# A change to a kernel

A Trainium2 kernel in Tile. Each change is traced through the code before it is run; then its result is given, and at the end why.

## The inputs

From the reference program:

~~~python
D_MODEL = 1024
BATCH = 1
SEQ = 1024
DEPTH = 1
D_MIX = D_MODEL
D_RWKV = D_MIX // 2
D_CONV = D_MIX - D_RWKV
HEAD_DIM = 64
N_RWKV_HEADS = D_RWKV // HEAD_DIM
N_CONV_GROUPS = D_CONV // HEAD_DIM
W_LORA = 32
A_LORA = 32
V_LORA = 32
G_LORA = 96
CONV_WIDTH = 31
FFN_CONV_WIDTH = 3
D_FF = 2816
GLU_COLS = 2 * D_CONV
RWKV_COLS = 3 * D_RWKV + W_LORA + A_LORA + G_LORA
COLS_FIRST = GLU_COLS + RWKV_COLS
COLS_REST = COLS_FIRST + V_LORA
RMS_EPS = 1e-6
LN_EPS = 1e-5
GN_EPS = 64e-5
kernel_name = "rwkv7_conformer_hymba_convffn_trunk"
_drawn_inputs = setup_inputs
def setup_inputs(seed: int = 0) -> dict:
    key = jax.random.key(seed)
    ks = iter(jax.random.split(key, 40))
    f32 = jnp.float32
    def nrm(shape, scale):
        return jax.random.normal(next(ks), shape, f32) * scale
    def unif(shape, lo, hi):
        return jax.random.uniform(next(ks), shape, f32, lo, hi)
    L, Lr = DEPTH, DEPTH - 1
    return {
        "x": nrm((BATCH, SEQ, D_MODEL), 1.0),
        "w_in_first": nrm((D_MODEL, COLS_FIRST), D_MODEL ** -0.5),
        "mu_first": unif((RWKV_COLS,), 0.0, 1.0),
        "w_in_rest": nrm((Lr, D_MODEL, COLS_REST), D_MODEL ** -0.5),
        "mu_rest": unif((Lr, RWKV_COLS + V_LORA), 0.0, 1.0),
        "vres_v0": nrm((Lr, D_RWKV), 0.5),
        "vres_up": nrm((Lr, V_LORA, D_RWKV), 0.1),
        "decay_w0": unif((L, D_RWKV), -6.0, 1.0),
        "decay_up": nrm((L, W_LORA, D_RWKV), 0.1),
        "iclr_a0": nrm((L, D_RWKV), 0.5),
        "iclr_up": nrm((L, A_LORA, D_RWKV), 0.1),
        "gate_up": nrm((L, G_LORA, D_RWKV), G_LORA ** -0.5),
        "k_k": 0.85 + nrm((L, D_RWKV), 0.05),
        "k_a": 1.0 + nrm((L, D_RWKV), 0.05),
        "r_k": nrm((L, N_RWKV_HEADS, HEAD_DIM), 0.1),
        "lnx_g": 1.0 + nrm((L, D_RWKV), 0.05),
        "lnx_b": nrm((L, D_RWKV), 0.01),
        "cconv_w": nrm((L, CONV_WIDTH, D_CONV), CONV_WIDTH ** -0.5),
        "cconv_b": nrm((L, D_CONV), 0.01),
        "cln_g": 1.0 + nrm((L, D_CONV), 0.05),
        "cln_b": nrm((L, D_CONV), 0.01),
        "w_out": nrm((L, D_MIX, D_MODEL), D_MIX ** -0.5),
        "norm_pre_mix": 1.0 + nrm((L, D_MODEL), 0.05),
        "norm_post_mix": 1.0 + nrm((L, D_MODEL), 0.05),
        "norm_pre_ffn": 1.0 + nrm((L, D_MODEL), 0.05),
        "norm_post_ffn": 1.0 + nrm((L, D_MODEL), 0.05),
        "ffn_up": nrm((L, D_MODEL, 2 * D_FF), D_MODEL ** -0.5),
        "ffn_conv_w": nrm((L, FFN_CONV_WIDTH, 2 * D_FF), FFN_CONV_WIDTH ** -0.5),
        "ffn_conv_b": nrm((L, 2 * D_FF), 0.01),
        "ffn_down": nrm((L, D_FF, D_MODEL), D_FF ** -0.5),
    }
def setup_inputs(seed=0):
    import zlib
    import numpy as np
    out = dict(_drawn_inputs(seed))
    spreads = {}
    factors = {'decay_up': 3.732, 'lnx_b': 8.0, 'cconv_b': 4.803, 'cln_b': 8.0, 'ffn_conv_b': 7.022}
    for name, (base, spread) in spreads.items():
        noise = np.random.default_rng([zlib.crc32(name.encode()), seed]).standard_normal(out[name].shape)
        drawn = base * np.exp(spread * noise) if base else spread * noise
        out[name] = __import__('jax').numpy.asarray(drawn.astype(out[name].dtype))
    for name, factor in factors.items():
        out[name] = (out[name] * factor).astype(out[name].dtype)
    return out
~~~

## The kernel

This version passes the check below. Parts that the changes do not touch are left out, as marked.

~~~python
import math
from contextlib import ExitStack, contextmanager
from itertools import islice
from types import SimpleNamespace
import numpy as np
import concourse.bacc as bacc
import concourse.bass as bass
import concourse.mybir as mybir
import concourse.tile as tile
from concourse.bass_utils import run_bass_kernel_spmd
F32 = mybir.dt.float32
F32R = mybir.dt.float32r
BF16 = mybir.dt.bfloat16
AF = mybir.ActivationFunctionType
ALU = mybir.AluOpType
AX = mybir.AxisListType
PSUM = bass.MemoryType.PSUM
DRAM = bass.MemoryType.DRAM
P = 128
SEQ = 1024
D = 1024
KT = D // P
HALF = 512
QUARTER = 256
CH = 64
NCH = QUARTER // CH
NH = 8
D_RWKV = 512
D_CONV = 512
W_LORA = 32
A_LORA = 32
G_LORA = 96
CONV_W = 31
D_FF = 2816
FT = D_FF // P
GLU = 2 * D_CONV
RMS_EPS = 1e-6
LN_EPS = 1e-5
GN_EPS = 64e-5
DECAY = math.exp(-0.5)
BUFS = {"v": 2, "gd": 1, "pt": 6, "kk": 1, "l8": 5, "ca": 6, "ck": 6, "r": 2,
        "mixr": 1, "co": 4, "po": 1, "c": 4, "t2": 2}
EARLY, EVERY = 8, 3
PRIO = {"first": -1000, "top": 100000, "rwkv": 1000, "norm": 200000, "conv": 300000, "proj": 400000}
PARAMS = [
    ("mu_r", 4), ("mu_k", 4), ("mu_v", 4), ("mu_wa", 1), ("mu_g", 1),
    ("k_k", 4), ("k_a", 4), ("r_k", 4), ("lnx_g", 4), ("lnx_b", 4),
    ("w0", 4), ("a0", 4), ("cb", 4), ("cln_g", 4), ("cln_b", 4),
    ("pre_mix", 8), ("pre_ffn", 8), ("cw", 4 * CONV_W),
    ("fw", 3 * 2 * FT), ("fb", 2 * FT),
]
POFF = {}
_o = 0
for _n, _c in PARAMS:
    POFF[_n] = _o
    _o += _c
NPAR = _o
CONSTS = [("ident", 128), ("blk", 128), ("mask", 65), ("scan", 256)]
COFF = {}
# ... lines 60 to 63 left out
NCONST = _o
def constants():
    c = np.zeros((P, NCONST), np.float32)
    def put(name, v):
        c[:, COFF[name][0]:COFF[name][1]] = v
    i = np.arange(P)
    put("ident", np.eye(P))
    put("blk", (i[:, None] // 64) == (i[None, :] // 64))
    put("mask", (i[:, None] % CH) <= np.arange(-1, CH)[None, :])
    put("scan", (np.arange(QUARTER) % CH != 0)[None, :])
    return c
class Trunk:
    def __init__(self, ctx, tc, a):
        self.ctx, self.tc, self.nc, self.a = ctx, tc, tc.nc, a
        self.at = dict(PRIO)
        self.n = 0
    def nm(self, s):
        self.n += 1
        return f"{s}_{self.n}"
    @contextmanager
    def stream(self, name):
        old, self.tc.cur_priority = self.tc.cur_priority, self.at[name]
        yield
        self.at[name], self.tc.cur_priority = self.tc.cur_priority, old
    def bank(self, tag="pb"):
        return self.psum.tile([P, 512], F32, tag=tag, bufs=self.banks[tag], name=self.nm(tag))
    def tl(self, tag, shape, dt=F32):
        return self.mix.tile(shape, dt, tag=tag, bufs=BUFS[tag], name=self.nm(tag))
    def par(self, name, j, n=P):
        c = POFF[name] + j
        return self.params[:n, c:c + 1]
    def con(self, name):
        return self.const[:, COFF[name][0]:COFF[name][1]]
    def mm(self, out, lhsT, rhs, start=True, stop=True, skip=False):
        return self.nc.tensor.matmul(out, lhsT, rhs, start=start, stop=stop, skip_group_check=skip)
    def after(self, i, first):
        self.tc.add_manual_dep(
            i.ins, first.ins.name,
            mybir.DependencyInfo(mybir.DependencyClass.NoSync, mybir.DependencyReason.DATA),
            reason="the bank's first matmul clears it")
    def chain(self, ins):
        for a, b in zip(ins, ins[1:]):
            self.after(b, a)
    def transpose(self, out, in_, n=P):
        self.nc.tensor.transpose(out, in_, self.con("ident")[:n, :n])
    def rstd(self, out, ssum, scale, eps, tag="var"):
        n = out.shape[1]
        v = self.small.tile([P, 8], F32, tag=tag, bufs=2, name=self.nm("var"))
        self.nc.vector.tensor_scalar(v[:, :n], ssum, scale, eps, ALU.mult, ALU.add)
        self.nc.gpsimd.tensor_tensor(out, v[:, :n], self.mhalf[:, :n], ALU.pow)
    def split(self, hi, lo, src, pool=False):
        eng = self.nc.gpsimd if pool else self.nc.vector
        return self.nc.scalar.copy(hi, src), eng.tensor_tensor(lo, src, hi.bitcast(F32), ALU.subtract)
    def weight(self, src, shape, held=False):
        with self.tc.high_priority():
            raw = self.wp.tile(shape, F32, tag="wr", bufs=3, name=self.nm("wr"))
            self.nc.sync.dma_start(raw, src)
            if held:
                hi, lo = (self.hp.tile(shape, F32R, tag="h", name=self.nm("w")) for _ in range(2))
            else:
                hi, lo = (self.wp.tile(shape, F32R, tag=t, bufs=2, name=self.nm(t)) for t in ("wh", "wl"))
            self.split(hi, lo, raw, True)
        return hi, lo
    def setup(self):
        nc, tc, ctx, a = self.nc, self.tc, self.ctx, self.a
        pool = lambda name, **kw: ctx.enter_context(tc.tile_pool(name=name, bufs=1, **kw))
        self.cp = pool("const")
        self.small = ctx.enter_context(tc.tile_pool(name="small", bufs=4))
        self.wp = ctx.enter_context(tc.tile_pool(name="wp", bufs=1))
        self.hp = ctx.enter_context(tc.tile_pool(name="hp", bufs=2 * KT))
        self.dp = pool("dram", space=DRAM)
        self.rowp = pool("rowp")
        cp = self.cp
        self.params = cp.tile([P, NPAR], F32, name="params")
        self.const = cp.tile([P, NCONST], F32, name="const")
        with self.stream("first"):
            nc.sync.dma_start(self.const[:, :P], a["consts"][:, :P])
        nc.sync.dma_start(self.params, a["params"])
        nc.sync.dma_start(self.const[:, P:], a["consts"][:, P:])
        self.mhalf = cp.tile([P, 8], F32, name="mhalf")
        nc.gpsimd.memset(self.mhalf, -0.5)
        self.mixd = self.dp.tile([SEQ, D], F32, name="mixd")
        self.x1d = self.dp.tile([SEQ, D], F32, name="x1d")
        self.ssq = cp.tile([P, 8, 4], F32, name="ssq")
        self.ecarry = cp.tile([P, 2, EARLY, 2], F32, name="ecarry")
    def setup_mixer(self, ctx):
        nc, tc, a = self.nc, self.tc, self.a
        pool = lambda name, bufs=1: ctx.enter_context(tc.tile_pool(name=name, bufs=bufs))
        cp = pool("mconst")
        self.mix = pool("mix")
        self.psum = ctx.enter_context(tc.tile_pool(name="psum", bufs=1, space=PSUM))
        self.banks = {"pb": 2, "pc": 1, "pe": 2}
        self.xs = [self.psum.tile([P, 512], F32, name=f"xs{g}") for g in range(2)]
        self.wa = cp.tile([P, HALF], F32, name="wa")
        self.dw = cp.tile([P, 16 + 1024], F32, name="dw")
        nc.gpsimd.memset(self.dw[0:64, 528:1040], 0.0)
        self.Y = self.psum.tile([P, 512], F32, name="Y")
        self.lora = cp.tile([G_LORA, D_RWKV], F32, name="lora")
        nc.sync.dma_start(self.lora, a["lora"][:G_LORA, 2])
        self.lw = cp.tile([96, 2, D_RWKV], F32R, name="lw")
        for e in range(2):
            raw = self.wp.tile([P, D_RWKV], F32, tag="wr", bufs=3, name=self.nm("wr"))
            nc.sync.dma_start(raw, a["lora"][:, e])
            nc.scalar.copy(self.lw[:, e], raw[0:96])
            low = self.lw[64:96, e]
            nc.gpsimd.tensor_tensor(low, raw[64:96], low.bitcast(F32), ALU.subtract)
        self.lx = cp.tile([96, 2, QUARTER], F32R, name="lx")
        n = POFF["k_k"]
        self.omu = cp.tile([P, n], F32, name="omu")
        nc.vector.tensor_scalar(self.omu, self.params[:, :n], -1.0, 1.0, ALU.mult, ALU.add)
        self.hw0 = cp.tile([P, 8], F32, name="hw0")
        nc.vector.tensor_scalar(self.hw0, self.params[:, POFF["w0"]:POFF["w0"] + 8], 0.5, None, ALU.mult)
        self.ka = cp.tile([P, 8], F32, name="ka")
# ... lines 177 to 181 left out
        self.carry = cp.tile([P, n], F32, name="carry")
        self.ccarry = cp.tile([P, 4, CONV_W - 1], F32, name="ccarry")
    def channels(self, rows, gname, hs, toks, tags=("pn",), diags=None):
        nc = self.nc
        n = len(rows) * P
        per = 512 // n
        for b, k0 in enumerate(range(0, KT, per)):
            ps = self.bank(tags[b % len(tags)])
            for i in range(per):
                k = k0 + i
                for t, row in enumerate(rows):
                    o = (k % 4) * P
                    out, src = ps[:, i * n + t * P:i * n + (t + 1) * P], row[k // 4][:, o:o + P]
                    if diags is None:
                        self.transpose(out, src)
                    else:
                        self.mm(out, src, diags[t])
            parts = [(self.par(gname, k0 + i), ps[:, i * n:(i + 1) * n], *hs[k0 + i]) for i in range(per)]
            for g, pv, hi, lo in parts:
                self.mark_hi = nc.scalar.activation(hi[:, toks], pv, AF.Copy, scale=g)
            for g, pv, hi, lo in parts:
                self.mark_lo = nc.vector.scalar_tensor_tensor(lo[:, toks], pv, g, hi[:, toks].bitcast(F32), ALU.mult, ALU.subtract)
    def pairs(self, what):
        return [tuple(self.hp.tile([P, HALF], F32R, tag="h", name=self.nm(what)) for _ in range(2))
                for _ in range(KT)]
    def load_rows(self, h, rows):
        for t, row in enumerate(rows):
            rs = slice(h * HALF + t * P, h * HALF + (t + 1) * P)
            for j in range(2):
                self.nc.sync.dma_start(row[j], self.a["x"][rs, j * 512:(j + 1) * 512])
    def norm_rows(self, rows):
        nc = self.nc
        for t, row in enumerate(rows):
            ss = self.small.tile([P, 4], F32, tag="ss", name=self.nm("ss"))
            if t % 2:
                bs = self.small.tile([P, 4, 6], F32, tag="gn", bufs=3, name=self.nm("bs"))[:, 0:2]
# ... lines 218 to 228 left out
            nc.vector.tensor_scalar(row[1], row[1], ss[:, 3:4], None, ALU.mult)
    def project(self, src, m, hs, halves=False):
        ps = self.bank()
        if halves:
            ws = [self.weight(src[j], [P, 4, m]) for j in range(2)]
            for ts in (slice(0, 256), slice(256, 512)):
                for k in range(KT):
                    (wh, wl), (hi, lo) = ws[k // 4], hs[k]
                    self.mm(ps[:m, ts], wh[:, k % 4], hi[:, ts], start=k == 0, stop=False)
                    self.mm(ps[:m, ts], wh[:, k % 4], lo[:, ts], start=False, stop=False)
                    self.mm(ps[:m, ts], wl[:, k % 4], hi[:, ts], start=False, stop=k == KT - 1)
            return ps
        for j in range(2):
            wh, wl = self.weight(src[j], [P, 4, m])
            for kk in range(4):
                hi, lo = hs[4 * j + kk]
                first, last = j == 0 and kk == 0, j == 1 and kk == 3
                self.mm(ps[:m], wh[:, kk], hi, start=first, stop=False)
                self.mm(ps[:m], wh[:, kk], lo, start=False, stop=False)
                self.mm(ps[:m], wl[:, kk], hi, start=False, stop=last)
        return ps
    def shift(self, ps, out, mu, h, n=P):
        nc = self.nc
        m = self.params[:n, mu:mu + 1]
        with self.tc.high_priority():
            nc.scalar.activation(out, ps[:n], AF.Copy, scale=self.omu[:n, mu:mu + 1])
            if h == 1:
                nc.vector.scalar_tensor_tensor(
                    out[:, 0:1], self.carry[:n, mu:mu + 1], m, out[:, 0:1], ALU.mult, ALU.add)
            else:
                nc.vector.tensor_copy(self.carry[:n, mu:mu + 1], ps[:n, HALF - 1:HALF])
            nc.vector.scalar_tensor_tensor(
                out[:, 1:], ps[:n, :HALF - 1], m, out[:, 1:], ALU.mult, ALU.add)
    def wa_in(self, h, hs, st):
        nc = self.nc
        ps = self.project(self.a["w_wa"], 64, hs)
        wa = self.wa[0:64]
        self.shift(ps, wa, POFF["mu_wa"], h, 64)
        nc.scalar.activation(wa[:W_LORA], wa[:W_LORA], AF.Tanh)
        st["wa"] = wa
    def gate_in(self, h, hs, st):
        nc = self.nc
        ps = self.project(self.a["w_g"], G_LORA, hs)
        g = self.tl("gd", [G_LORA, HALF])
        self.shift(ps, g, POFF["mu_g"], h, G_LORA)
        nc.scalar.activation(g, g, AF.Tanh, scale=0.5)
        nc.vector.tensor_scalar(g, g, 0.5, 0.5, ALU.mult, ALU.add)
        st["g"] = g
    def rkv_in(self, h, hs, st, name):
        name, pp = name
        j = "rkv".index(name)
        if name == "v":
            t = self.tl("v", [P, 2, HALF])
        else:
            t = self.row("row", 4).rearrange("p (l t) -> p l t", l=2)
        for l in range(2):
            i = 4 * j + 2 * pp + l
            ps = self.project(self.a["w_in"][i], P, hs, h == 0 and name == "k" and pp == l == 0)
            self.shift(ps, t[:, l], POFF["mu_r"] + i, h)
        st[name, pp] = t
    def glu_in(self, h, hs, st, i):
        nc, a = self.nc, self.a
        ps2 = self.project(a["w_in"][16 + i], P, hs)
        c = self.tl("c", [P, CONV_W - 1 + HALF])
        with self.tc.high_priority():
            nc.scalar.activation(c[:, CONV_W - 1:], ps2, AF.Tanh, scale=0.5)
        ps1 = self.project(a["w_in"][12 + i], P, hs)
        if h == 0:
            nc.gpsimd.memset(c[:, :CONV_W - 1], 0.0)
        else:
            nc.gpsimd.tensor_copy(c[:, :CONV_W - 1], self.ccarry[:, i])
        with self.tc.high_priority():
            nc.vector.scalar_tensor_tensor(c[:, CONV_W - 1:], c[:, CONV_W - 1:], 1.0, ps1, ALU.add, ALU.mult)
        if h == 0:
            nc.gpsimd.tensor_copy(self.ccarry[:, i], c[:, HALF:])
        st["c", i] = c
    def conv(self, st, i):
        nc = self.nc
        c, co, acc = st["c", i], self.tl("co", [P, HALF]), self.bank("pc")
        st["co", i] = co
        w = lambda j: self.par("cw", i * CONV_W + j)
        nc.scalar.activation(acc, c[:, :HALF], AF.Identity, scale=w(0), bias=self.par("cb", i))
        for j in range(1, CONV_W):
            out = co if j == CONV_W - 1 else acc
            nc.vector.scalar_tensor_tensor(out, c[:, j:j + HALF], w(j), acc, ALU.mult, ALU.add)
    def conv_norm(self, st):
        nc = self.nc
        co = [st["co", i] for i in range(4)]
        for t in range(4):
            sl = slice(t * P, (t + 1) * P)
            ps = self.bank("pc")
            for i in range(4):
                self.transpose(ps[:, i * P:(i + 1) * P], co[i][:, sl])
            bs = self.small.tile([P, 6], F32, tag="cs", name=self.nm("bs"))
            nc.vector.bn_stats(bs, ps)
            mv = self.small.tile([P, 4], F32, tag="cs", name=self.nm("mv"))
            nc.vector.bn_aggr(mv[:, 0:2], bs)
            self.rstd(mv[:, 2:3], mv[:, 1:2], 1.0, LN_EPS, "cv")
            xn = self.tl("t2", [P, D_CONV])
            nc.vector.tensor_scalar(xn, ps, mv[:, 0:1], mv[:, 2:3], ALU.subtract, ALU.mult)
            ps = self.bank("pc")
            for i in range(4):
                self.transpose(ps[:, i * P:(i + 1) * P], xn[:, i * P:(i + 1) * P])
            for i in range(4):
                st["normed"] = nc.scalar.activation(co[i][:, sl], ps[:, i * P:(i + 1) * P], AF.Silu,
                                     bias=self.par("cln_b", i), scale=self.par("cln_g", i))
    def elementwise(self, w):
        nc = self.nc
        st, off = w.st, w.off
        tok = slice(off, off + QUARTER)
        w3 = lambda t: t.rearrange("p l (c t) -> p l c t", c=NCH)
        flat = lambda t: t.rearrange("p l t -> p (l t)")
        temp = lambda: self.tl("pt", [P, 2, QUARTER])
        halves = [slice(l * QUARTER, (l + 1) * QUARTER) for l in range(2)]
        w.GE = self.small.tile([P, NCH, NH], F32, tag="GE", bufs=2, name=self.nm("GE"))
        w.AR, w.BK = (self.tl("l8", [P, 4, NCH, 2, CH]) for _ in range(2))
        kk4 = self.tl("kk", [P, 4, QUARTER])
        for e in range(2):
            x, hi, lo = st["wa"][32 * e:32 * e + 32, tok], slice(32 * e, 32 * e + 32), slice(32 - 32 * e, 64 - 32 * e)
            nc.scalar.copy(self.lx[hi, e], x)
            nc.scalar.copy(self.lx[64:96, e], x)
            nc.vector.tensor_tensor(self.lx[lo, e], x, self.lx[hi, e].bitcast(F32), ALU.subtract)
        for pp in range(2):
            k, kk = st["k", pp][:, :, tok], kk4[:, 2 * pp:2 * pp + 2]
            ss = self.bank("pe")
            for l in range(2):
                nc.scalar.activation(kk[:, l], k[:, l], AF.Square, scale=self.par("k_k", 2 * pp + l))
# ... lines 356 to 360 left out
        for pp in range(2):
# ... lines 362 to 385 left out
            gd = self.small.tile([P, 2 * NCH], F32, tag="gd", bufs=4, name=self.nm("gd"))
# ... lines 387 to 405 left out
    def scores(self, w, j):
        nc = self.nc
        AR, BK = w.AR, w.BK
# ... lines 409 to 412 left out
        for c in (2 * j, 2 * j + 1):
            CA = self.tl("ca", [P, NH, CH])
# ... lines 415 to 424 left out
    def keys(self, w):
# ... lines 426 to 430 left out
        for c in range(NCH):
# ... lines 432 to 434 left out
            CK = self.tl("ck", [P, NH, CH])
# ... lines 436 to 443 left out
    def bonus(self, w):
        nc = self.nc
        for pp in range(2):
            bo = self.bank("pe")
            b = w.bon[pp]
            self.mm(bo, self.con("blk"), b.rearrange("p l t -> p (l t)"))
            nc.vector.tensor_tensor(b, bo.rearrange("p (l t) -> p l t", l=2),
                                    w.st["v", pp][:, :, w.off:w.off + QUARTER], ALU.mult)
    def inverses(self, w):
# ... lines 453 to 462 left out
        for j in range(1, 15):
            n = 15 - j
            tmp = self.small.tile([P, 56], F32, tag="sub", bufs=1, name=self.nm("sub"))
# ... lines 466 to 469 left out
    def merge(self, w):
# ... lines 471 to 484 left out
        U = NCH * NH
# ... lines 486 to 511 left out
        def second(c, ps, tm, u):
            return self.mm(ps[0:32, u * 32:(u + 1) * 32], tm[:, u], RT[32:64, 8 * c + u, 32:64])
        def done(c, ps):
            us = slice(8 * c, 8 * c + 8)
            nc.scalar.copy(RT[0:32, us, 32:64], heads(ps[0:32, 0:256]))
            if c % 2:
                cs = slice(c - 1, c + 1)
                for hd in range(2):
                    w.merged = nc.scalar.copy(lv[64:128, hd, :, cs], w.AR[64 * hd:64 * hd + 64, :, cs, 0])
# ... lines 521 to 539 left out
    def values(self, w, c):
        R = w.R[c]
        for g in range(2):
            ps = self.xs[g][0:64, 256:512]
            for l in range(2):
                self.transpose(ps[:, l * P:(l + 1) * P],
                               w.st["v", g][:, l, w.off + c * CH:w.off + (c + 1) * CH])
            self.nc.scalar.copy(R[0:64, 4 * g:4 * g + 4], ps.rearrange("p (h t) -> p h t", h=4))
    def recurrence(self, w, c, mixr, last):
        nc = self.nc
        Lq, RT, R, CA, CK, Y, xs = w.L, w.RT, w.R[c], w.CA[c], w.CK[c], self.Y[0:64], self.xs
# ... lines 551 to 562 left out
        XG = []
        for g, gs in enumerate(groups):
            x = self.small.tile([P, 4, CH], F32, tag="XG", bufs=2, name=self.nm("XG"))
# ... lines 566 to 590 left out
    def finish(self, w, j, mixr):
# ... lines 592 to 594 left out
        y = ms.rearrange("p a (b t) -> p a b t", b=2)
        y2 = self.bank("pe").rearrange("p (a b t) -> p a b t", a=4, b=2)
        s = self.small.tile([P, 3, 4, 2], F32, tag="gn", name=self.nm("gn"), bufs=3)
        bc = lambda t: t.unsqueeze(3).broadcast_to([P, 4, 2, CH])
        f8 = lambda t: t.rearrange("p a b -> p (a b)")
        nc.vector.tensor_reduce(s[:, 0], y, AX.X, ALU.add)
        nc.vector.tensor_scalar(s[:, 0], s[:, 0], -1.0 / CH, None, ALU.mult)
# ... lines 602 to 605 left out
        nc.vector.tensor_tensor(y, y, bc(s[:, 2]), ALU.mult)
        ps, gp = self.bank("pe"), self.bank("pe")
        for p in range(4):
            o = slice(p * P, (p + 1) * P)
# ... lines 610 to 616 left out
        for pp in range(2):
            two = ms[:, 2 * pp:2 * pp + 2]
            nc.vector.tensor_tensor(two, two, w.bon[pp][:, :, j * P:(j + 1) * P], ALU.add)
        nc.vector.tensor_tensor(ms, ms, gp.rearrange("p (a t) -> p a t", a=4), ALU.mult)
    def w_out(self, h, mixr, co, behind=None):
        nc = self.nc
        if h == 0:
            acts = self.pairs("m")
        else:
            acts = []
            for _ in range(2):
                two = [self.tl("l8", [P, 4, HALF], F32R) for _ in range(2)]
                acts += [tuple(b[:, k] for b in two) for k in range(4)]
        with ExitStack() as gate:
            if behind is not None:
                gate.enter_context(self.tc.issue_after(behind.ins))
            for k in range(KT):
                self.split(*acts[k], mixr[:, k] if k < 4 else co[k - 4])
        def evac(ch, pss, post):
            for b, ps in enumerate(pss):
                o = self.tl("t2", [P, 512])
                with self.tc.high_priority():
                    nc.vector.tensor_tensor(
                        o.rearrange("p (t c) -> p t c", t=2), ps.rearrange("p (t c) -> p t c", t=2),
                        post.unsqueeze(1).broadcast_to([P, 2, 256]), ALU.mult)
                    for t in range(2):
                        tt = 4 * h + 2 * b + t
                        c = slice(t * 256, (t + 1) * 256)
                        nc.scalar.activation(ps[:, c], ps[:, c], AF.Square, accum_out=self.ssq[:, tt, ch:ch + 1])
                r = h * HALF + b * 256
                nc.sync.dma_start(
                    self.mixd[r:r + 256, ch * 256:(ch + 1) * 256].rearrange("(t p) c -> p t c", t=2),
                    o.rearrange("p (t c) -> p t c", t=2))
        for ch in range(4):
            post = self.tl("po", [P, 256])
            nc.sync.dma_start(post, self.a["post_mix"][:, ch * 256:(ch + 1) * 256].broadcast_to([P, 256]))
            pss = [self.bank(), self.bank()]
            first = [None, None]
            for k2 in range(KT // 2):
                wh, wl = self.weight(self.a["w_out"][ch, k2], [P, 2, 256])
                for t in range(4):
                    for kk in range(2):
                        k = 2 * k2 + kk
                        hi, lo = acts[k]
                        s = slice(t * P, (t + 1) * P)
                        out = pss[t // 2][:, (t % 2) * 256:(t % 2 + 1) * 256]
                        start = k == 0 and t % 2 == 0
                        i = self.mm(out, hi[:, s], wh[:, kk], start=start, stop=False, skip=True)
                        if start:
                            first = i
                        elif k == 0 and kk == 0:
                            self.after(i, first)
                        self.mm(out, hi[:, s], wl[:, kk], start=False, stop=False, skip=True)
                        self.mm(out, lo[:, s], wh[:, kk], start=False, stop=k == KT - 1, skip=True)
            evac(ch, pss, post)
    def setup_ffn(self, ctx):
        nc, tc = self.nc, self.tc
        pool = lambda name, bufs=1: ctx.enter_context(tc.tile_pool(name=name, bufs=bufs))
        cp = pool("fconst")
        self.psum = ctx.enter_context(tc.tile_pool(name="psum2", bufs=1, space=PSUM))
        self.banks = {"pb": 6, "pn": 2}
        self.nrowp = pool("nrowp")
        self.ap = pool("actp", 2 * FT)
        self.f2p = pool("f2p", 6)
        self.post_ffn = cp.tile([P, D], F32, name="post_ffn")
        nc.sync.dma_start(self.post_ffn, self.a["post_ffn"].broadcast_to([P, D]))
        self.fcarry = cp.tile([P, 2, FT, 2], F32, name="fcarry")
        self.fss = cp.tile([P, 8, 2], F32, name="fss")
    def row(self, tag, n):
        return (self.rowp if tag == "row" else self.nrowp).tile([P, D], F32, tag=tag, bufs=n, name=self.nm(tag))
    def norm_ffn(self, h, row, piece, hs, ahead=2, tags=("pn",), dg=None):
        nc = self.nc
        rows, diags = [], []
        cut = lambda c: slice(c * 512, (c + 1) * 512)
        def channels(tp):
            if not tp:
                hs.extend(self.pairs("f"))
            ts = slice(2 * tp, 2 * tp + 2)
            self.channels(rows[ts], "pre_ffn", hs, slice(tp * 256, (tp + 1) * 256), tags, diags[ts] or None)
        r = self.small.tile([P, 8], F32, tag="nr", bufs=1, name=self.nm("nr"))
        sf = self.small.tile([P, 4, 4], F32, tag="sf", bufs=1, name=self.nm("sf"))
        nc.vector.tensor_reduce(r[:, 0:4], self.ssq[:, 4 * h:4 * h + 4], AX.X, ALU.add)
        self.rstd(r[:, 4:8], r[:, 0:4], 1.0 / D, RMS_EPS)
        for t in range(4):
# ... lines 701 to 703 left out
            rs = slice(tt * P, (tt + 1) * P)
            x, s = row(), sf[:, t]
            nc.sync.dma_start(x, self.a["x"][rs])
            for c in range(2):
                m = piece()
                nc.sync.dma_start(m, self.mixd[rs, cut(c)])
                nc.vector.scalar_tensor_tensor(x[:, cut(c)], m, r[:, 4 + t:5 + t], x[:, cut(c)], ALU.mult, ALU.add)
                nc.scalar.activation(m, x[:, cut(c)], AF.Square, accum_out=s[:, c:c + 1])
            nc.sync.dma_start(self.x1d[rs], x)
            nc.vector.tensor_tensor(s[:, 2:3], s[:, 0:1], s[:, 1:2], ALU.add)
            self.rstd(s[:, 3:4], s[:, 2:3], 1.0 / D, RMS_EPS)
            if dg is None:
                nc.scalar.activation(x, x, AF.Copy, scale=s[:, 3:4])
            else:
                nc.vector.tensor_scalar(dg[:, t], self.con("ident"), s[:, 3:4], None, ALU.mult)
                diags.append(dg[:, t])
            rows.append((x[:, :512], x[:, 512:]))
            yield
        channels(1)
    def ffn_pair(self, h, hs, i, temp, out=None):
        nc = self.nc
        accs = []
        for br in range(2):
            ch = br * FT + i
            ps = self.project(self.a["ffn_up"][ch], P, hs)
            acc = temp()
            carry = (self.ecarry if i < EARLY else self.fcarry)[:, br, i]
            w = lambda j: self.par("fw", j * 2 * FT + ch)
            with self.tc.high_priority():
                nc.scalar.activation(acc, ps, AF.Identity, scale=w(2), bias=self.par("fb", ch))
                if h == 0:
                    nc.scalar.copy(carry, ps[:, HALF - 2:])
                for j in (1, 0):
                    o = 2 - j
                    nc.vector.scalar_tensor_tensor(acc[:, o:], ps[:, :HALF - o], w(j), acc[:, o:], ALU.mult, ALU.add)
                    if h == 1:
                        nc.vector.scalar_tensor_tensor(acc[:, :o], carry[:, j:], w(j), acc[:, :o],
                                                       ALU.mult, ALU.add)
            accs.append(acc)
        nc.scalar.activation(accs[0], accs[0], AF.Gelu_apprx_tanh)
        out = accs[0] if out is None else out
        nc.vector.tensor_tensor(out, accs[0], accs[1], ALU.mult)
        return out
    def act_pair(self, src):
        hi = self.ap.tile([P, HALF], F32R, tag="act", name=self.nm("ahi"))
        lo = self.ap.tile([P, HALF], F32R, tag="act", name=self.nm("alo"))
        return (hi, lo), self.split(hi, lo, src)
    def ffn_up(self, h, hs, side, every, early=()):
        temp = lambda: self.f2p.tile([P, HALF], F32, tag="f2", name=self.nm("acc"))
        acts = [self.act_pair(e)[0] for e in early]
        for i in range(len(early), FT):
            pair, marks = self.act_pair(self.ffn_pair(h, hs, i, temp))
            acts.append(pair)
            if (i - len(early)) % every == every - 1:
                with self.tc.issue_after(marks[0].ins), self.tc.issue_after(marks[1].ins):
                    next(side, None)
        return acts
    def ffn_out(self, tt, f, x):
        nc = self.nc
        rs = slice(tt * P, (tt + 1) * P)
        s = self.small.tile([P, 2], F32, tag="ss", name=self.nm("ss"))
        nc.vector.tensor_tensor(s[:, 0:1], self.fss[:, tt, 0:1], self.fss[:, tt, 1:2], ALU.add)
        self.rstd(s[:, 1:2], s[:, 0:1], 1.0 / D, RMS_EPS)
        for c in range(2):
            cs = slice(c * 512, (c + 1) * 512)
            nc.vector.scalar_tensor_tensor(x[:, cs], f[:, cs], s[:, 1:2], x[:, cs], ALU.mult, ALU.add)
            nc.sync.dma_start(self.a["out"][rs, cs], x[:, cs])
    def ffn_down(self, h, acts, out):
        nc = self.nc
        rows = [None] * 4
        def evac(t, ch, ps):
            tt = 4 * h + t
            if ch == 0:
                rows[t] = self.row("row", 4), self.row("nrow", 4)
                nc.sync.dma_start(rows[t][1], self.x1d[tt * P:(tt + 1) * P])
            f, x = rows[t]
            cs = slice(ch * 512, (ch + 1) * 512)
            junk = self.f2p.tile([P, 512], F32, tag="f2", name=self.nm("junk"))
            with self.tc.high_priority():
                nc.scalar.activation(junk, ps, AF.Square, accum_out=self.fss[:, tt, ch:ch + 1])
                nc.vector.tensor_tensor(f[:, cs], ps, self.post_ffn[:, cs], ALU.mult)
                if ch:
                    out(tt, f, x)
        def mms(ps, k, t, wh, wl):
            hi, lo = acts[k]
            s = slice(t * P, (t + 1) * P)
            self.mm(ps, hi[:, s], wh, start=k == 0, stop=False)
            self.mm(ps, hi[:, s], wl, start=False, stop=False)
            self.mm(ps, lo[:, s], wh, start=False, stop=k == FT - 1)
        for ch in range(2):
            pss = [self.bank() for _ in range(4)]
            held = KT if h == 1 and ch == 1 else 0
            for k in range(FT - held):
                w = self.weight(self.a["ffn_down"][ch, k], [P, 512])
                for t in range(4):
                    mms(pss[t], k, t, *w)
            ws = [self.weight(self.a["ffn_down"][ch, k], [P, 512], True) for k in range(FT - held, FT)]
            for t in range(4):
                for i, w in enumerate(ws):
                    mms(pss[t], FT - held + i, t, *w)
                evac(t, ch, pss[t])
    def run(self):
        self.setup()
        sts = [{}, {}]
        with ExitStack() as ctx:
            self.setup_mixer(ctx)
            h0, early = self.mixer(sts)
        with ExitStack() as ctx:
            self.setup_ffn(ctx)
            h1 = []
            norm = self.norm_ffn(1, lambda: self.row("nrow", 4),
                                 lambda: self.f2p.tile([P, HALF], F32, tag="f2", name=self.nm("m")), h1, 3)
            acts = self.ffn_up(0, h0, islice(norm, 3), EVERY, early)
            list(norm)
            outs = []
            self.ffn_down(0, acts, lambda *a: outs.append(a))
            acts = self.ffn_up(1, h1, (self.ffn_out(*a) for a in outs), 2)
            self.ffn_down(1, acts, self.ffn_out)
    def mixer(self, sts):
        nc, tc = self.nc, self.tc
        W = [None] * 4
        mixes = [None] * 2
        def project(h, hs, names):
            with self.stream("proj"):
                for n in names.split():
                    if n == "w":
                        self.wa_in(h, hs, sts[h])
                    elif n == "g":
                        self.gate_in(h, hs, sts[h])
                    elif n[0] == "u":
                        self.glu_in(h, hs, sts[h], int(n[1]))
                    else:
                        self.rkv_in(h, hs, sts[h], (n[0], int(n[1])))
        def weave(*parts):
            with self.stream("rwkv"):
                parts = list(parts)
                while parts:
                    parts = [p for p in parts if next(p, parts) is None]
        def quarter(q):
            W[q] = SimpleNamespace(off=(q % 2) * QUARTER, st=sts[q // 2], GD=[], bon=[], R=[], CA=[], CK=[])
            return self.elementwise(W[q])
        def chunk(q, c):
            with self.stream("rwkv"):
                if c == 0:
                    W[q].R.append(self.R)
                self.values(W[q], c)
                self.recurrence(W[q], c, mixes[q // 2], q == 3 and c == NCH - 1)
        def step(fn, q, *args):
            if q < 4:
                with self.stream("rwkv"):
                    fn(W[q], *args)
        def prepare(q):
            c = lambda i: chunk(q - 1, i) if q else None
            f = lambda i: step(self.finish, q - 1, i, mixes[(q - 1) // 2]) if q else None
            c(0)
            step(self.scores, q, 0)
            step(self.scores, q, 1)
            c(1)
            step(self.keys, q)
            step(self.inverses, q)
            if q != 2:
                step(self.bonus, q)
            c(2)
            if q % 2:
                weave(self.merge(W[q]))
            c(3)
            f(0)
            f(1)
            if q in (0, 2):
                weave(self.merge(W[q]), quarter(q + 1))
        def conv(h, i, behind=None):
            with ExitStack() as gate, self.stream("conv"):
                if behind is not None:
                    gate.enter_context(tc.issue_after(behind.ins))
                self.conv(sts[h], i)
        def conv_norm(h):
            with self.stream("conv"):
                self.conv_norm(sts[h])
        def channels(rows, hs):
            with self.stream("norm"):
                self.channels(rows, "pre_mix", hs, slice(0, HALF), ("pe", "pb", "pb"))
        cut = lambda t: (t[:, :512], t[:, 512:])
        with self.stream("norm"):
            two = [self.tl("l8", [P, 2, D]) for _ in range(2)]
            rows = [cut(two[t // 2][:, t % 2]) for t in range(4)]
            with self.stream("first"):
                self.load_rows(0, rows)
            hs = self.pairs("h")
            for b in range(2):
                two = rows[2 * b:2 * b + 2]
                self.norm_rows(two)
                self.channels(two, "pre_mix", hs, slice(b * QUARTER, (b + 1) * QUARTER), ("pe", "pb", "pb"))
        self.R = self.tl("r", [P, NH, CH])
        nc.vector.memset(self.R[64:128], 0.0)
        project(0, hs, "k0 w k1 r0 r1")
        with self.stream("norm"):
            two = self.tl("mixr", [P, 2, D])
            rows = [cut(two[:, t]) for t in range(2)]
            rows += [tuple(self.tl(n, [P, 512]) for _ in range(2)) for n in ("ck", "co")]
            self.load_rows(1, rows)
            with tc.issue_after(self.mark_hi.ins), tc.issue_after(self.mark_lo.ins):
                self.norm_rows(rows)
        weave(quarter(0))
        project(0, hs, "v0 v1 g")
        prepare(0)
        project(0, hs, "u0 u1")
        conv(0, 0)
        conv(0, 1, W[0].mark)
        project(0, hs, "u2 u3")
        hs = self.pairs("h")
        channels(rows, hs)
        mixes[0] = self.tl("mixr", [P, 4, HALF])
        prepare(1)
        project(1, hs, "k0 k1 w r0 r1")
        weave(quarter(2))
        conv(0, 2, W[1].mark)
        conv(0, 3, W[1].mark)
        conv_norm(0)
        project(1, hs, "u0 u1 u2 u3")
        prepare(2)
        project(1, hs, "v0 v1 g")
        step(self.bonus, 2)
        conv(1, 0, sts[0]["normed"])
        conv(1, 1, sts[0]["normed"])
        with self.stream("proj"):
            self.w_out(0, mixes[0], [sts[0]["co", i] for i in range(4)])
        mixes[1] = self.tl("mixr", [P, 4, HALF])
        prepare(3)
        with self.stream("top"):
            h0 = []
            dg = self.tl("kk", [P, 4, QUARTER]).rearrange("p a (b t) -> p (a b) t", b=2)
            list(self.norm_ffn(0, lambda: self.row("row", 4), lambda: self.tl("pt", [P, HALF]), h0, 2,
                               ("pb",), dg))
        conv(1, 2, W[3].mark)
        conv(1, 3)
        conv_norm(1)
        early = []
        with self.stream("proj"):
            for i in range(0, EARLY, 2):
                two = self.row("row", 4)
                for l in range(2):
                    early.append(self.ffn_pair(0, h0, i + l, lambda: self.tl("pt", [P, HALF]),
                                               two[:, l * HALF:(l + 1) * HALF]))
        prepare(4)
        with self.stream("proj"):
            self.w_out(1, mixes[1], [sts[1]["co", i] for i in range(4)], W[3].merged)
        return h0, early
def pack(ins):
    f = lambda n: np.asarray(ins[n], np.float32)
    out = {}
    out["x"] = f("x").reshape(SEQ, D)
    w = f("w_in_first")
    def kmajor(cols):
        m = cols.shape[1]
        return np.ascontiguousarray(cols.reshape(2, 4, P, m).transpose(0, 2, 1, 3))
    q0 = GLU
    starts = [q0 + i * P for i in range(12)] + [i * P for i in range(8)]
    out["w_in"] = np.stack([kmajor(w[:, s:s + P]) for s in starts])
# ... lines 962 to 970 left out
    def rows(m, nk):
        return np.ascontiguousarray(m.reshape(nk, P, 2, 512).transpose(2, 0, 1, 3))
    out["w_out"] = np.ascontiguousarray(
        f("w_out")[0].reshape(KT // 2, 2, P, 4, 256).transpose(3, 0, 2, 1, 4))
    out["ffn_down"] = rows(f("ffn_down")[0], FT)
    up = f("ffn_up")[0]
    out["ffn_up"] = np.ascontiguousarray(up.reshape(2, 4, P, 2 * FT, P).transpose(3, 0, 2, 1, 4))
    mu = f("mu_first")
    def pad(v):
        r = np.zeros(P, np.float32)
        r[:v.size] = v
        return r
# ... lines 983 to 999 left out
def build(nc, arrays):
    a = {n: nc.dram_tensor(n, v.shape, F32, kind="ExternalInput").ap() for n, v in arrays.items()}
    a["out"] = nc.dram_tensor("out", (SEQ, D), F32, kind="ExternalOutput").ap()
    with tile.TileContext(nc, schedule_with_timeline_sim=True) as tc, ExitStack() as ctx:
        Trunk(ctx, tc, a).run()
def kernel(**inputs):
    arrays = pack(inputs)
    nc = bacc.Bacc("TRN2", target_bir_lowering=False, num_devices=1)
    build(nc, arrays)
    res = run_bass_kernel_spmd(nc, [arrays], core_ids=[0])
    return np.asarray(res.results[0]["out"]).reshape(np.shape(inputs["x"]))
~~~

## The check

Each version is built for the chip and then run in the instruction-level simulator with its race detector on. The run must end, and the outputs must be finite and agree with the reference within bounds. A version can fail by a data race, a semaphore race, a deadlock, NaN or inf, wrong values, a read of memory that it has not written, or a refusal by the build. The simulator fills memory that was never written with NaN and refuses most reads of bytes that still belong to an earlier tile. Tile gives a tile its slot at its first write; tiles of one tag take their slots in the order in which the code first writes them, while other ready work may be reordered; a deadlock over slots is found when the kernel is built.

## Change 1, to the kernel above

~~~diff
--- before.py
+++ after.py
@@ -40,7 +40,7 @@
 DECAY = math.exp(-0.5)
 BUFS = {"v": 2, "gd": 1, "pt": 6, "kk": 1, "l8": 5, "ca": 6, "ck": 6, "r": 2,
         "mixr": 1, "co": 4, "po": 1, "c": 4, "t2": 2}
-EARLY, EVERY = 8, 3
+EARLY, EVERY = 12, 2
 PRIO = {"first": -1000, "top": 100000, "rwkv": 1000, "norm": 200000, "conv": 300000, "proj": 400000}
 PARAMS = [
     ("mu_r", 4), ("mu_k", 4), ("mu_v", 4), ("mu_wa", 1), ("mu_g", 1),
@@ -650,7 +650,7 @@
         for ch in range(4):
             post = self.tl("po", [P, 256])
             nc.sync.dma_start(post, self.a["post_mix"][:, ch * 256:(ch + 1) * 256].broadcast_to([P, 256]))
-            pss = [self.bank(), self.bank()]
+            pss = self.xs if ch == 1 else [self.bank("pe" if h and ch == 2 else "pb") for _ in range(2)]
             first = [None, None]
             for k2 in range(KT // 2):
                 wh, wl = self.weight(self.a["w_out"][ch, k2], [P, 2, 256])
@@ -856,8 +856,16 @@
             c = lambda i: chunk(q - 1, i) if q else None
             f = lambda i: step(self.finish, q - 1, i, mixes[(q - 1) // 2]) if q else None
             c(0)
+            if q == 2:
+                c(1)
+                f(0)
             step(self.scores, q, 0)
             step(self.scores, q, 1)
+            if q == 2:
+                c(2)
+                c(3)
+                f(1)
+                c = f = lambda i: None
             c(1)
             step(self.keys, q)
             step(self.inverses, q)
@@ -909,9 +917,9 @@
         project(0, hs, "u0 u1")
         conv(0, 0)
         conv(0, 1, W[0].mark)
-        project(0, hs, "u2 u3")
-        hs = self.pairs("h")
+        h_0, hs = hs, self.pairs("h")
         channels(rows, hs)
+        project(0, h_0, "u2 u3")
         mixes[0] = self.tl("mixr", [P, 4, HALF])
         prepare(1)
         project(1, hs, "k0 k1 w r0 r1")
@@ -939,11 +947,15 @@
         conv_norm(1)
         early = []
         with self.stream("proj"):
-            for i in range(0, EARLY, 2):
-                two = self.row("row", 4)
-                for l in range(2):
-                    early.append(self.ffn_pair(0, h0, i + l, lambda: self.tl("pt", [P, HALF]),
-                                               two[:, l * HALF:(l + 1) * HALF]))
+            for i in range(EARLY):
+                if i >= 8:
+                    out = self.hp.tile([P, HALF], F32, tag="h", name=self.nm("a"))
+                elif i % 2:
+                    out = two[:, HALF:]
+                else:
+                    two = self.row("row", 4)
+                    out = two[:, :HALF]
+                early.append(self.ffn_pair(0, h0, i, lambda: self.tl("pt", [P, HALF]), out))
         prepare(4)
         with self.stream("proj"):
             self.w_out(1, mixes[1], [sts[1]["co", i] for i in range(4)], W[3].merged)
~~~

### Trace

**Step 1. Diff inventory.**
- Hunk 1: `EARLY` 8→12, `EVERY` 3→2. Touches `ecarry` (`[P, 2, EARLY, 2]`), the `i < EARLY` choice in `ffn_pair`, and the side cadence of `ffn_up(0)`.
- Hunk 2: in `w_out`, the banks for `ch == 1` become `self.xs`; for `h == 1`, `ch == 2` they come from `pe`.
- Hunk 3: in `prepare(2)`, the chunks and finishes of quarter 1 move around `scores`, and `c`, `f` become no-ops.
- Hunk 4: `project(0, ..., "u2 u3")` moves behind `self.pairs("h")` and `channels(rows, hs)`. Touches `hp` tag `h` and PSUM tags `pe`, `pb`.
- Hunk 5: early outputs 8 to 11 become `hp` tiles of tag `h`.

**Step 2. Hunk 1, indices and carries.** `ecarry` grows from 2·8·2·4 = 128 to 192 bytes per partition, which is small. Is each carry written under the name by which it is read? For `h == 0`, pairs 0..11 write `ecarry[:, br, i]`, and pairs 12..21 write `fcarry[:, br, i]`. For `h == 1` the same test `i < EARLY` picks the same tile. `nc.scalar.copy(carry, ps[:, HALF - 2:])` fills both columns. This closes.

**Step 3. Hunk 1, side work.** `ffn_up(0)` runs `i` = 12..21. `(i - 12) % 2 == 1` holds at 13, 15, 17, 19 and 21, so there are five calls against `islice(norm, 3)`. `next(side, None)` tolerates exhaustion, and `list(norm)` finishes the generator. Twelve `early` entries take 24 `act` tiles of 44, and 22 pairs take exactly 44. This closes.

**Step 4. Hunk 2.** Each `xs[g]` is `[P, 512]` F32, one full bank, as `bank()` gives. PSUM totals pb 2 + pc 1 + pe 2 + xs 2 + Y 1 = 8 banks, unchanged. Are the accumulation flags still right? `start = k == 0 and t % 2 == 0` fires once per bank. The odd `t` is held behind it by `self.after(i, first)`. The Trainium skill's PSUM page says that `first_mm` clears the bits of the whole bank over the quadrants written, so the second column half overwrites and then accumulates. Does `xs` carry state across `w_out(0)`, called between `prepare(2)` and `prepare(3)`? `values` rewrites its part of `xs` for each chunk before copying it out. The rest of the use of `xs` is in omitted lines of `recurrence`; nothing is guessed about it. `evac` reads and rewrites the banks on VectorE and ScalarE, both legal for PSUM with F32. Tile orders two engines on the same tile.

**Step 5. Hunk 3.** For `q == 2` the order is c(0), c(1), f(0), scores 0 and 1, c(2), c(3), f(1); afterwards every `c` and `f` call does nothing. The chunks of quarter 1 still run in order 0, 1, 2, 3, once each. `merge(W[1])` was woven in `prepare(1)`, so its results precede them in code. `finish` 0 follows chunk 1 and `finish` 1 follows chunk 3. In the old order both finishes came after all four chunks, so does f(0) read chunks 2 or 3? Its bonus slice is `j * P:(j + 1) * P`, 128 tokens or two chunks of 64, matching chunks 0 and 1; the source lines of `finish` are left out. For `ca`, four tiles of quarter 1 are present and two are finished before four more are requested: 2 + 4 = 6 slots. No fault is shown.

**Step 6. Hunk 4, slots of tag `h`.** `self.hp` has `bufs=2 * KT` = 16. `pairs` makes 8 · 2 = 16 tiles. The first `hs` (now `h_0`) therefore fills all 16 slots. The new `hs` needs a slot at its first write, `nc.scalar.activation(hi[:, toks], ...)` in `channels`. When does a slot of `h_0` become free? A release depends on all accessors of the tile, and `project(0, h_0, "u2 u3")` reads hi and lo of all eight pairs. So no slot frees before the last of those matmuls. Before the change, `u2 u3` stood ahead of the new first writes.

**Step 7. Can the scheduler run `u2 u3` first?** `channels` has four rows, `n` = 512 and `per` = 1, giving eight banks with tags pe, pb, pb, pe, pb, pb, pe, pb. That is five `pb` banks ahead, in code order, of the four `pb` banks of `glu_in` for u2 and u3, since `project` calls `self.bank()` with tag `pb`. The transposes into the banks of k = 1 and k = 2 read only rows, so they can fill both `pb` slots. Their evacuations need `hs[1]` and `hs[2]`, first written after `hs[0]`; none has a slot. The third `pb` bank (k = 4) waits for one of those two, and u2's bank comes after it in tag order. Reordering ready work does not help, because u2 is not ready without a bank.

**Step 8. The cycle.** `hs[0]` hi waits for a release of an `h_0` tile. That release waits for the u2 and u3 matmuls. These wait for a `pb` bank behind the `pb` banks of `channels`. Those wait for evacuations into `hs`, which wait for an `h` slot. Could other slots serve? The `h` tag appears elsewhere only in later code: `pairs("m")`, `pairs("f")`, held weights, and the new early tiles. Sixteen slots are all there are, so the cycle closes on every schedule.

**Step 9. Hunk 5.** `h0` comes from `self.pairs("f")`, again 16 tiles filling tag `h`. It is read later by `self.ffn_up(0, h0, ...)` for pairs 12..21, outside the mixer. The early tile for `i` = 8 needs a seventeenth slot at `tensor_tensor(out, accs[0], accs[1])`. Meanwhile `pt` has six slots: pairs 8, 9 and 10 hold all six with their accumulators, and pair 11 gets none. Its product and evacuation stall, so the mixer pools cannot empty. Pair 12 onward also needs its `act` tiles after the split of `early[8]`, and `f2` has only six buffers. The `h0` slots therefore never free. This is a second cycle, independent of the first. The F32 dtype in an F32R tag has the same size and is no issue.

**Step 10. Weighing.** The index, carry, flag and bank changes close where they are printed. Two slot cycles remain, both certain: tag `h` against `pb` at the second `channels`, met first, and tag `h` against `h0` at early pair 8. Neither is a space refusal, since the pool sizes hardly change. The forecast is a deadlock over slots, found while the kernel is being scheduled in the build.

Verdict before the run: it deadlocks (chance of passing: 3 in 100).

### Result

The version deadlocked.

~~~text
DeadlockException: Deadlock detected!
Tile po_738_4792 (needed by I-4793, InstDMACopy from kernel.py::652) is waiting for a slot of tag 'po' of pool 'mix' (bufs=1); all of that tag's slots are held by po_721_4658.
Tile mixr_337_1955 (needed by I-2013, InstTensorCopy from kernel.py::590) is waiting for a slot of tag 'mixr' of pool 'mix' (bufs=1); all of that tag's slots are held by mixr_111_653.
Tile pe_305_1783 (needed by I-1784, InstMatmult from kernel.py::108) is waiting for a slot of tag 'pe' of pool 'psum' (bufs=2); all of that tag's slots are held by pe_299_1741, pe_302_1762.
Tile h_283_1725 (needed by I-1746, InstActivation from kernel.py::201) is waiting for a slot of tag 'h' of pool 'hp' (bufs=16); all of that tag's slots are held by h_10_135, h_11_136, h_12_137, h_13_138, h_14_139, h_15_140, h_16_141, h_17_142, h_18_143, h_19_144, h_20_145, h_5_130, h_6_131, h_7_132, h_8_133, h_9_134.
Tile wh_317_1839 (needed by I-1841, InstTensorCopy from kernel.py::116) is waiting for a slot of tag 'wh' of pool 'wp' (bufs=2); all of that tag's slots are held by wh_309_1800, wh_312_1818.
Tile pb_303_1769 (needed by I-1770, InstMatmult from kernel.py::108) is waiting for a slot of tag 'pb' of pool 'psum' (bufs=2); all of that tag's slots are held by pb_300_1748, pb_301_1755.
Tile wr_326_1895 (needed by I-1896, InstDMACopy from kernel.py::120) is waiting for a slot of tag 'wr' of pool 'wp' (bufs=3); all of that tag's slots are held by wr_316_1837, wr_319_1855, wr_323_1877.
If the tiles on a line above must be live at the same time, raise bufs= for their tag or give some of them another tag.
  line 1020, in kernel: build(nc, arrays)
  line 1015, in build: with tile.TileContext(nc, schedule_with_timeline_sim=True) as tc, ExitStack() as ctx:
~~~

## Trying a fix

Step 8 found it: h_283_1725 lacks a slot while 16 tiles, h_5_130 to h_20_145, hold tag h, and pb_303_1769 waits behind pb_300_1748 and pb_301_1755. Step 9's cycle stands behind it; the 16 h0 tiles leave early pairs 8 to 11 nowhere to go.

~~~diff
--- before.py
+++ after.py
@@ -41,5 +41,5 @@
 BUFS = {"v": 2, "gd": 1, "pt": 6, "kk": 1, "l8": 5, "ca": 6, "ck": 6, "r": 2,
         "mixr": 1, "co": 4, "po": 1, "c": 4, "t2": 2}
-EARLY, EVERY = 12, 2
+EARLY, EVERY = 8, 2
 PRIO = {"first": -1000, "top": 100000, "rwkv": 1000, "norm": 200000, "conv": 300000, "proj": 400000}
 PARAMS = [
@@ -918,7 +918,7 @@
         conv(0, 0)
         conv(0, 1, W[0].mark)
-        h_0, hs = hs, self.pairs("h")
+        project(0, hs, "u2 u3")
+        hs = self.pairs("h")
         channels(rows, hs)
-        project(0, h_0, "u2 u3")
         mixes[0] = self.tl("mixr", [P, 4, HALF])
         prepare(1)
~~~

The last readers of the first 16 h tiles now precede the second set's first writes. With EARLY at 8, the four row tiles hold every early output, so h0 needs no seventeenth slot. EVERY = 2, the borrowed banks and the order in prepare(2) stay. The side generator is called seven times and islice stops it at three. Left-out uses of xs in recurrence, now shared with w_out, are the main risk; no tile pool grows. Chance of passing: 82 in 100.

The patched version passed the check.

The pass shows that the build finds no slot deadlock any more; the patched version was not run on a chip. The patch cures the fault for the check. It gives up the reorder of "u2 u3" and the four extra early pairs, so the branch `if i >= 8:` is never taken. Step 9's cycle was not tested alone. Raising `bufs=2 * KT` is untried and does not fit by itself: the pools open in the mixer already fill nearly all of the about 208 KiB of SBUF.

## Why change 1 failed

The deciding rule is in the statement of the check: a tile gets its slot at its first write, and tiles of one tag are first written in code order. A slot returns only after its tile's last use. Before the change, `project(0, hs, "u2 u3")` stood ahead of `self.pairs("h")`, and all early outputs lay in `row` tiles, outside tag `h`.

On a chip. The build stops while the instructions are being ordered, so no program exists and nothing reaches a chip.

The trace in hindsight. The forecast of a deadlock was right, and steps 6 to 8 decided it. Step 6 overstates one point: a slot of `h_0` frees after the last matmul that reads its own tile, in the second projection of u3, and not only after the last of all those matmuls. The cycle is the same, since that projection also needs a `pb` bank. Step 4 left the omitted lines of `recurrence` open, and step 5 could not see those of `finish`, as both say; the failure settled neither. The patched version keeps the bank and chunk changes, and its pass found no fault in them. Step 9's second cycle follows from the printed code, but the first hid it, and the patch removed both together, so no run showed it alone.

To carry over. When a consumer is moved behind the first writes of the next tiles of its operand's tag, count the slots. Then check whether the consumer also needs a slot of any other tag, here a PSUM bank, that is queued behind the producer that waits for those slots. After finding one cycle, count the same tag at its other new uses.
